# Expert phase of the MoE block: expert weights owned by a longer-lived object and prefetched during routing, and the per-block pipeline in run_experts split into halves

A Trainium2 kernel in raw Bass, reviewed for correctness before it was run.

## The reference

~~~python
import jax, jax.numpy as jnp
from jax import lax
import numpy as np
D_MODEL = 1024
BATCH = 1
SEQ = 2048
DEPTH = 1
CHUNK = 64
MIX_WIDTH = D_MODEL
HEAD_DIM = 64
SB_WIDTH = MIX_WIDTH // 2
SB_HEADS = SB_WIDTH // HEAD_DIM
RW_WIDTH = MIX_WIDTH - SB_WIDTH
RW_HEADS = RW_WIDTH // HEAD_DIM
DECAY_LORA = 32
AAA_LORA = 32
GATE_LORA = 96
Q_BLOCK = 128
SB_COLS = 3 * SB_WIDTH
RW_COLS = 3 * RW_WIDTH + DECAY_LORA + AAA_LORA + GATE_LORA
IN_COLS = SB_COLS + RW_COLS
N_GROUPS = 4
EXPERTS_PER_GROUP = 8
N_EXPERTS = N_GROUPS * EXPERTS_PER_GROUP
TOP_K = 2
D_EXPERT = 512
EXPERT_BLOCK = 128
NORM_EPS = 1e-6
LN_X_EPS = 64e-5
kernel_name = 'hybrid_stickbreak_rwkv7_hmoe_block'
def rms_norm(x, gain):
    xf = x.astype(jnp.float32)
    y = xf * lax.rsqrt(jnp.mean(xf * xf, axis=-1, keepdims=True) + NORM_EPS)
    return (y * gain.astype(jnp.float32)).astype(x.dtype)
def stick_breaking_attention(q, k, v):
    S, d = q.shape[2], q.shape[3]
    scale = d ** -0.5
    outs = []
    for blk in range(S // Q_BLOCK):
        t0 = blk * Q_BLOCK
        end = t0 + Q_BLOCK
        z = jnp.einsum('bhtd,bhsd->bhts', q[:, :, t0:end], k[:, :, :end]).astype(jnp.float32) * scale
        t_idx = t0 + jnp.arange(Q_BLOCK)[:, None]
        s_idx = jnp.arange(end)[None, :]
        causal = s_idx < t_idx
        log_keep = jnp.where(causal, jax.nn.log_sigmoid(-z), 0.0)
        suffix = lax.cumsum(log_keep, axis=3, reverse=True)
        after = jnp.concatenate([suffix[..., 1:], jnp.zeros_like(suffix[..., :1])], axis=-1)
        weights = jnp.where(causal, jnp.exp(jax.nn.log_sigmoid(z) + after), 0.0)
        outs.append(jnp.einsum('bhts,bhsd->bhtd', weights.astype(v.dtype), v[:, :, :end]))
    return jnp.concatenate(outs, axis=2)
def token_shift(p, mu):
    prev = jnp.pad(p, ((0, 0), (1, 0), (0, 0)))[:, :-1]
    return p + (prev - p) * mu
def rwkv7_time_mix(p, mu, w0, w_up, a0, a_up, g_up, k_k, k_a, r_k, ln_w, ln_b):
    B, S, _ = p.shape
    f32 = jnp.float32
    pf = token_shift(p.astype(f32), mu.astype(f32))
    c = RW_WIDTH
    r = pf[..., :c]
    k = pf[..., c:2 * c]
    v = pf[..., 2 * c:3 * c]
    wd = pf[..., 3 * c:3 * c + DECAY_LORA]
    ad = pf[..., 3 * c + DECAY_LORA:3 * c + DECAY_LORA + AAA_LORA]
    gd = pf[..., 3 * c + DECAY_LORA + AAA_LORA:]
    w = -jax.nn.softplus(-(w0.astype(f32) + jnp.tanh(wd) @ w_up.astype(f32))) - 0.5
    decay = jnp.exp(-jnp.exp(w))
    a = jax.nn.sigmoid(a0.astype(f32) + ad @ a_up.astype(f32))
    g = jax.nn.sigmoid(gd) @ g_up.astype(f32)
    heads = lambda t: t.reshape(B, S, RW_HEADS, HEAD_DIM)
    r, k, v, decay, a = heads(r), heads(k), heads(v), heads(decay), heads(a)
    kk = k * k_k.astype(f32).reshape(RW_HEADS, HEAD_DIM)
    kk = kk / jnp.maximum(jnp.sqrt(jnp.sum(kk * kk, axis=-1, keepdims=True)), 1e-12)
    k = k * (1.0 + (a - 1.0) * k_a.astype(f32).reshape(RW_HEADS, HEAD_DIM))
    xs = tuple(jnp.moveaxis(t, 1, 0) for t in (r, decay, k, v, -kk, kk * a))
    def step(state, inp):
        r_t, w_t, k_t, v_t, a_t, b_t = inp
        sa = jnp.einsum('bhvk,bhk->bhv', state, a_t)
        state = (state * w_t[:, :, None, :] + sa[..., None] * b_t[:, :, None, :]
                 + v_t[..., None] * k_t[:, :, None, :])
        return state, jnp.einsum('bhvk,bhk->bhv', state, r_t)
    state0 = jnp.zeros((B, RW_HEADS, HEAD_DIM, HEAD_DIM), f32)
    _, y = lax.scan(step, state0, xs)
    y = jnp.moveaxis(y, 0, 1)
    mean = jnp.mean(y, axis=-1, keepdims=True)
    var = jnp.mean(jnp.square(y - mean), axis=-1, keepdims=True)
    yn = ((y - mean) * lax.rsqrt(var + LN_X_EPS) * ln_w.astype(f32).reshape(RW_HEADS, HEAD_DIM)
          + ln_b.astype(f32).reshape(RW_HEADS, HEAD_DIM))
    bonus = jnp.sum(r * k * r_k.astype(f32), axis=-1, keepdims=True) * v
    out = (yn + bonus).reshape(B, S, c) * g
    return out.astype(p.dtype)
def hierarchical_moe(h, w_rg, w_re, w_g, w_u, w_d):
    B, S, D = h.shape
    hf = h.reshape(-1, D)
    n_tok = B * S
    group_logits = (hf @ w_rg).astype(jnp.float32)
    group_prob = jax.nn.softmax(group_logits, axis=-1)
    group_idx = jnp.argmax(group_logits, axis=-1).astype(jnp.int32)
    group_gate = jnp.take_along_axis(group_prob, group_idx[:, None], axis=-1)
    exp_logits = (hf @ w_re).astype(jnp.float32).reshape(n_tok, N_GROUPS, EXPERTS_PER_GROUP)
    in_group = jnp.take_along_axis(exp_logits, group_idx[:, None, None], axis=1)[:, 0]
    top_p, top_i = lax.top_k(jax.nn.softmax(in_group, axis=-1), TOP_K)
    gates = group_gate * top_p / jnp.sum(top_p, axis=-1, keepdims=True)
    eid = (group_idx[:, None] * EXPERTS_PER_GROUP + top_i.astype(jnp.int32)).reshape(-1)
    n_slot = n_tok * TOP_K
    order = jnp.argsort(eid).astype(jnp.int32)
    sorted_eid = eid[order]
    counts = jnp.zeros((N_EXPERTS,), jnp.int32).at[eid].add(1)
    padded = (counts + EXPERT_BLOCK - 1) // EXPERT_BLOCK * EXPERT_BLOCK
    pad_end = jnp.cumsum(padded).astype(jnp.int32)
    pad_start = pad_end - padded
    start = jnp.cumsum(counts).astype(jnp.int32) - counts
    dest_sorted = pad_start[sorted_eid] + jnp.arange(n_slot, dtype=jnp.int32) - start[sorted_eid]
    slot_dest = jnp.zeros((n_slot,), jnp.int32).at[order].set(dest_sorted)
    n_rows = (n_slot + EXPERT_BLOCK - 1) // EXPERT_BLOCK * EXPERT_BLOCK + N_EXPERTS * EXPERT_BLOCK
    n_blocks = n_rows // EXPERT_BLOCK
    token_of_slot = jnp.arange(n_slot, dtype=jnp.int32) // TOP_K
    buf = jnp.zeros((n_rows, D), h.dtype).at[slot_dest].set(hf[token_of_slot])
    block_start = jnp.arange(n_blocks, dtype=jnp.int32) * EXPERT_BLOCK
    block_eid = jnp.minimum(jnp.sum((pad_end[None, :] <= block_start[:, None]).astype(jnp.int32), axis=1),
                            N_EXPERTS - 1)
    def expert_block(args):
        xb, e = args
        return (jax.nn.silu(xb @ w_g[e]) * (xb @ w_u[e])) @ w_d[e]
    out = lax.map(expert_block, (buf.reshape(n_blocks, EXPERT_BLOCK, D), block_eid)).reshape(n_rows, D)
    y = jnp.sum(out[slot_dest].reshape(n_tok, TOP_K, D) * gates[..., None].astype(h.dtype), axis=1)
    return y.reshape(B, S, D)
def setup_inputs(seed: int = 0) -> dict:
    key = jax.random.key(seed)
    ks = jax.random.split(key, 24)
    L = DEPTH
    f32 = jnp.float32
    nrm = lambda k, shape: jax.random.normal(k, shape, f32)
    lin = lambda k, shape, fan_in: nrm(k, shape) * fan_in ** -0.5
    return {
        'x': nrm(ks[0], (BATCH, SEQ, D_MODEL)),
        'norm1_gain': 1.0 + 0.1 * nrm(ks[1], (L, D_MODEL)),
        'w_in': lin(ks[2], (L, D_MODEL, IN_COLS), D_MODEL),
        'sb_q_gain': 1.0 + 0.1 * nrm(ks[3], (L, HEAD_DIM)),
        'sb_k_gain': 1.0 + 0.1 * nrm(ks[4], (L, HEAD_DIM)),
        'rw_shift_mu': jax.random.uniform(ks[5], (L, RW_COLS), f32),
        'rw_w0': jax.random.uniform(ks[6], (L, RW_WIDTH), f32, minval=-6.5, maxval=-1.5),
        'rw_w_up': 0.1 * lin(ks[7], (L, DECAY_LORA, RW_WIDTH), DECAY_LORA),
        'rw_a0': 0.1 * nrm(ks[8], (L, RW_WIDTH)),
        'rw_a_up': lin(ks[9], (L, AAA_LORA, RW_WIDTH), AAA_LORA),
        'rw_g_up': lin(ks[10], (L, GATE_LORA, RW_WIDTH), GATE_LORA),
        'rw_k_k': 0.85 + 0.05 * nrm(ks[11], (L, RW_WIDTH)),
        'rw_k_a': 1.0 + 0.05 * nrm(ks[12], (L, RW_WIDTH)),
        'rw_r_k': 0.1 * nrm(ks[13], (L, RW_HEADS, HEAD_DIM)),
        'rw_ln_w': 1.0 + 0.1 * nrm(ks[14], (L, RW_WIDTH)),
        'rw_ln_b': 0.02 * nrm(ks[15], (L, RW_WIDTH)),
        'w_out': lin(ks[16], (L, MIX_WIDTH, D_MODEL), MIX_WIDTH),
        'norm2_gain': 1.0 + 0.1 * nrm(ks[17], (L, D_MODEL)),
        'w_router_group': lin(ks[18], (L, D_MODEL, N_GROUPS), D_MODEL),
        'w_router_expert': lin(ks[19], (L, D_MODEL, N_EXPERTS), D_MODEL),
        'w_exp_gate': lin(ks[20], (L, N_EXPERTS, D_MODEL, D_EXPERT), D_MODEL),
        'w_exp_up': lin(ks[21], (L, N_EXPERTS, D_MODEL, D_EXPERT), D_MODEL),
        'w_exp_down': lin(ks[22], (L, N_EXPERTS, D_EXPERT, D_MODEL), D_EXPERT),
    }
def reference(x, norm1_gain, w_in, sb_q_gain, sb_k_gain, rw_shift_mu, rw_w0, rw_w_up, rw_a0,
              rw_a_up, rw_g_up, rw_k_k, rw_k_a, rw_r_k, rw_ln_w, rw_ln_b, w_out, norm2_gain,
              w_router_group, w_router_expert, w_exp_gate, w_exp_up, w_exp_down):
    B, S, _ = x.shape
    for l in range(DEPTH):
        h = rms_norm(x, norm1_gain[l])
        proj = h @ w_in[l]
        sb = proj[..., :SB_COLS]
        q = rms_norm(sb[..., :SB_WIDTH].reshape(B, S, SB_HEADS, HEAD_DIM), sb_q_gain[l]).transpose(0, 2, 1, 3)
        k = rms_norm(sb[..., SB_WIDTH:2 * SB_WIDTH].reshape(B, S, SB_HEADS, HEAD_DIM), sb_k_gain[l]).transpose(0, 2, 1, 3)
        v = sb[..., 2 * SB_WIDTH:].reshape(B, S, SB_HEADS, HEAD_DIM).transpose(0, 2, 1, 3)
        sb_out = stick_breaking_attention(q, k, v).transpose(0, 2, 1, 3).reshape(B, S, SB_WIDTH)
        rw_out = rwkv7_time_mix(proj[..., SB_COLS:], rw_shift_mu[l], rw_w0[l], rw_w_up[l], rw_a0[l],
                                rw_a_up[l], rw_g_up[l], rw_k_k[l], rw_k_a[l], rw_r_k[l],
                                rw_ln_w[l], rw_ln_b[l])
        mix = jnp.concatenate([sb_out, rw_out], axis=-1)
        x = x + mix @ w_out[l]
        h2 = rms_norm(x, norm2_gain[l])
        x = x + hierarchical_moe(h2, w_router_group[l], w_router_expert[l],
                                 w_exp_gate[l], w_exp_up[l], w_exp_down[l])
    return x
_drawn_inputs = setup_inputs
def setup_inputs(seed=0):
    import zlib
    import numpy as np
    out = dict(_drawn_inputs(seed))
    spreads = {}
    factors = {'rw_w_up': 7.651, 'rw_ln_b': 3.108}
    for name, (base, spread) in spreads.items():
        noise = np.random.default_rng([zlib.crc32(name.encode()), seed]).standard_normal(out[name].shape)
        drawn = base * np.exp(spread * noise) if base else spread * noise
        out[name] = __import__('jax').numpy.asarray(drawn.astype(out[name].dtype))
    for name, factor in factors.items():
        out[name] = (out[name] * factor).astype(out[name].dtype)
    return out
~~~

## The kernel before

This version passed the check below.

Parts that the change does not touch are left out, as marked.

~~~python
from contextlib import ExitStack
import concourse.bass as bass
from concourse import mybir
F32 = mybir.dt.float32
I32 = mybir.dt.int32
U32 = mybir.dt.uint32
ALU = mybir.AluOpType
ACT = mybir.ActivationFunctionType
AX_X = mybir.AxisListType.X
P = 128
SEQ, D = 2048, 1024
NT = SEQ // P
KT = D // P
HD = 64
SBW = D // 2
SB_COLS = 3 * SBW
LW, LA, LG = 32, 32, 96
RW_COLS = 3 * SBW + LW + LA + LG
IN_COLS = SB_COLS + RW_COLS
PAIRS = SBW // P
N_GROUPS, PER_GROUP = 4, 8
NE = N_GROUPS * PER_GROUP
FF = 512
MAX_BLOCKS = 2 * SEQ // P + NE
TABLE = MAX_BLOCKS + SEQ // P + 1
NORM_EPS, LN_X_EPS = 1e-6, 64e-5
EXP_HALF = 0.6065306597126334
class Program:
    def __init__(self, nc, stack):
        self.stack = stack
        self.gates_passed = [stack.enter_context(nc.semaphore(f"gates_passed_{e}")) for e in "sp act pe dve pool".split()]
CREDIT = 16
# ... lines 33 to 38 left out
def makers(nc, ctx, program):
    def sb(name, shape, dt=F32):
        return ctx.enter_context(nc.sbuf_tensor(name, shape, dt))
    def pb(name, shape):
        return ctx.enter_context(nc.psum_tensor(name, shape, F32))
    def sem(name):
        return program.stack.enter_context(nc.semaphore(name))
# ... lines 46 to 51 left out
def project_tokens(nc, program, h_all, x, norm1_gain, w_in, sb_q_gain, sb_k_gain, qT_dram, kT_dram, v_dram):
    with ExitStack() as ctx:
# ... lines 54 to 94 left out
        with nc.Block() as block:
            @block.sync
            def _(sp):
                def load(t, s):
                    sp.dma_start(x_t[:, s, :], x[0, bass.ds(t * P, P), :]).then_inc(x_loaded[s], 16)
                def store(t, s):
# ... lines 101 to 122 left out
            def _(pool):
                pool.memset(eps[:, :], NORM_EPS)
                identity(pool, ident[:, :]).then_inc(consts, 1)
                pool.drain()
                pool.sem_inc(consts, 1)
                with pool.Fori(0, NT // 2) as i:
                    for s in range(2):
                        t = i * 2 + s
                        pool.wait_ge(h_ready, CREDIT + t * 2 + 2)
                        pool.sem_inc(on_pool, 1)
                        pool.tensor_copy(h_all[:, :, bass.ds(t * P, P)], hT[:, s, :, :]).then_inc(h_kept, 1)
            def tile_pairs(eng, one_tile):
                for s in range(2):
# ... lines 136 to 142 left out
            def _(act):
# ... lines 144 to 149 left out
                def copy_turned(t):
                    act.wait_ge(qk_turned, CREDIT + t + 1)
                    act.wait_ge(stored, CREDIT + t * 48)
                    for half in range(2):
                        act.copy(qkT[:, 4 * half:4 * half + 4, :], qkT_ps[:, 4 * half:4 * half + 4, :]).then_inc(qkT_ready, 1)
                def one_tile(t, s, first, last):
                    for part in range(3):
# ... lines 157 to 162 left out
                        act.wait_ge(projected, t * 3 + part + 1)
                        act.copy(qkv[:, s, part, :], qkv_ps[:, part, :]).then_inc(qkv_copied, 1)
                    act.wait_ge(qk_summed, t + 1)
                    act.activation(qk_root[:, :], qk_sum[:, :], ACT.Sqrt, bias=eps[:, :], scale=1.0 / HD).then_inc(qk_rooted, 1)
# ... lines 167 to 180 left out
            def _(dve):
# ... lines 182 to 186 left out
                def keep_h(t, s):
                    dve.wait_ge(x_turned, t + 1)
                    dve.wait_ge(h_kept, t + 1)
                    for half in range(2):
                        ks = slice(4 * half, 4 * half + 4)
                        dve.tensor_tensor(hT[:, s, ks, :], xT_ps[:, ks, :],
                                          gain[:, ks].unsqueeze(2).to_broadcast([P, 4, P]), ALU.mult).then_inc(h_ready, 1)
                def one_tile(t, s, first, last):
                    if not last:
# ... lines 196 to 216 left out
                for half in range(2):
                    ks = slice(4 * half, 4 * half + 4)
                    dve.tensor_tensor(hT[:, 0, ks, :], xT_ps[:, ks, :],
                                      gain[:, ks].unsqueeze(2).to_broadcast([P, 4, P]), ALU.mult).then_inc(h_ready, 1)
                scale_x(1, 1)
                tile_pairs(dve, one_tile)
            @block.tensor
            def _(pe):
                def turn_x(t, s):
                    pe.wait_ge(scaled, CREDIT + t + 1)
                    pe.wait_ge(h_ready, CREDIT + t * 2)
                    for k in range(KT):
                        done = pe.transpose(xT_ps[:, k, :], x_t[:, s, k * P:(k + 1) * P], ident[:, :])
# ... lines 230 to 236 left out
                def one_tile(t, s, first, last):
                    pe.wait_ge(h_ready, CREDIT + t * 2 + 2)
                    for part in range(3):
                        pe.wait_ge(qkv_copied, CREDIT + t * 3 - 2 + part)
# ... lines 241 to 252 left out
def project_channels(nc, program, h_all, w_in, rw_shift_mu, pT_dram):
    with ExitStack() as ctx:
        sb, pb, sem = makers(nc, ctx, program)
        NFULL = RW_COLS // P
        REST = RW_COLS - NFULL * P
        LOOPED = NFULL // 2 * 2
        GT = 512
        NG = SEQ // GT
# ... lines 261 to 275 left out
        NCH = NFULL + 1
        give_credit(nc, mixed)
        with nc.Block() as block:
            @block.sync
            def _(sp):
                def load(c, s, width=P):
                    src = w_in[0, :, bass.ds(c * P + SB_COLS, width)].rearrange("(k p) c -> p k c", p=P)
                    sp.dma_start(w[:, s, :, 0:width], src).then_inc(w_loaded[s], 16)
                def store(c, s, width=P):
                    sp.wait_ge(mixed, CREDIT + c + 1)
# ... lines 286 to 320 left out
            def _(act):
                act.sem_inc(copied, 2 * NG)
                act.wait_ge(zeroed, 1)
                def chunk(c, s, n, width=P):
                    act.wait_ge(mixed, CREDIT + c)
                    for g in range(NG):
                        act.wait_ge(projected, c * NG + g + 1)
                        act.copy(p_raw[0:width, 1 + g * GT:1 + (g + 1) * GT], p_ps[0:width, s, g, :]).then_inc(copied, 1)
                with act.Fori(0, LOOPED // 2) as i:
                    for s in range(2):
# ... lines 331 to 352 left out
def stick_breaking(nc, program, qT_dram, kT_dram, v_dram, mixT_dram):
    with ExitStack() as ctx:
        sb, pb, sem = makers(nc, ctx, program)
        CH = 512
        SLOTS = 3
        ZR = 3
        SCALE = HD ** -0.5
# ... lines 360 to 362 left out
        NU, NCH = len(units), first[-1]
# ... lines 364 to 394 left out
        with nc.Block() as block:
            @block.sync
            def _(sp):
                with sp.Fori(0, PAIRS) as j:
# ... lines 399 to 402 left out
                    for t in range(NT):
                        sp.wait_ge(oT_copied, CREDIT + j * NT + t + 1)
                        sp.dma_start(mixT_dram[bass.ds(j * P, P), t * P:(t + 1) * P], oT_sb[:, t % 2, :]).then_inc(stored[t % 2], 16)
                for s in range(2):
                    sp.wait_ge(stored[s], CREDIT + 16 * PAIRS * NT // 2)
            @block.tensor
            def _(pe):
# ... lines 410 to 438 left out
                def turn_out(j, t):
                    pe.wait_ge(o_copied, CREDIT + j * NT + t + 1)
                    pe.wait_ge(oT_copied, CREDIT + j * NT + t)
                    pe.transpose(oT_ps, o_sb[:, :], ident[:, :]).then_inc(o_turned, 1)
                with pe.Fori(0, PAIRS) as j:
                    pe.wait_ge(qkv_loaded, j * 48 + 48)
# ... lines 445 to 459 left out
            def _(act):
                def copy_out(j, t):
                    act.wait_ge(weighed, CREDIT + j * NCH + first[2 * t + 2])
                    act.wait_ge(o_turned, CREDIT + j * NT + t)
                    act.copy(o_sb[:, :], o_ps[t % 2]).then_inc(o_copied, 1)
                def copy_turned(j, t):
                    act.wait_ge(o_turned, CREDIT + j * NT + t + 1)
                    if t >= 2:
                        act.wait_ge(stored[t % 2], CREDIT + j * (8 * NT) + 16 * (t // 2))
                    else:
                        act.wait_ge(stored[t % 2], CREDIT + j * (8 * NT))
                    act.copy(oT_sb[:, t % 2, :], oT_ps).then_inc(oT_copied, 1)
                with act.Fori(0, PAIRS) as j:
                    for u, (t, h) in enumerate(units):
# ... lines 474 to 478 left out
                        for c in range(n_chunks[u]):
# ... lines 480 to 483 left out
                            act.activation(keep[:, u % SLOTS, cols], z_ps[n % ZR][:, 0:w], ACT.Sigmoid, scale=-SCALE)
                            act.activation(take[:, u % SLOTS, cols], z_ps[n % ZR][:, 0:w], ACT.Sigmoid, scale=SCALE).then_inc(z_read, 1)
                    copy_out(j, NT - 2)
                    copy_turned(j, NT - 3)
# ... lines 488 to 491 left out
            def _(pool):
                identity(pool, ident[:, :]).then_inc(consts, 1)
                def mask(j, u):
                    t, slot = units[u][0], u % SLOTS
# ... lines 496 to 502 left out
                def weight(j, u):
                    t, slot = units[u][0], u % SLOTS
                    L = (t + 1) * P
# ... lines 506 to 514 left out
            def _(dve):
                def scan(j, u):
                    t, slot = units[u][0], u % SLOTS
                    L = (t + 1) * P
# ... lines 519 to 532 left out
class Stream:
    def __init__(self, p, sb, pb):
        C, NC, GT = HD, 512 // HD, 512
# ... lines 536 to 557 left out
def time_mixing(nc, program, w0, w_up, a0, a_up, g_up, k_k, k_a, r_k, ln_w, ln_b, pT_dram, mixT_dram):
    with ExitStack() as ctx:
        sb, pb, sem = makers(nc, ctx, program)
        C = HD
        GT = 512
        NG, NC = SEQ // GT, GT // C
        HC = NC // 2
        LEVELS = (2, 4, 8, 16, 32)
        NL = len(LEVELS)
        LORA = 3 * SBW
# ... lines 568 to 593 left out
        N_CONSTS = 2
        N_WEIGHTS = 10 * 2
# ... lines 596 to 604 left out
        with nc.Block() as block:
            @block.sync
            def _(sp):
                def load_lora(g):
                    ts = bass.ds(g * GT, GT)
                    sp.dma_start(wd[:, :], pT_dram[LORA:LORA + LW, ts]).then_inc(lora_loaded, 16)
                    sp.dma_start(ad[:, :], pT_dram[LORA + LW:LORA + LW + LA, ts]).then_inc(lora_loaded, 16)
                    sp.dma_start(gd[:, :], pT_dram[LORA + LW + LA:LORA + LW + LA + LG, ts]).then_inc(lora_loaded, 16)
                def load(st, i, g):
                    for a in range(3):
                        sp.dma_start(st.rkv[:, a, :], pT_dram[bass.ds((i * 2 + st.p) * P + a * SBW, P), bass.ds(g * GT, GT)]).then_inc(loaded[st.p], 16)
                def store(st, i, g, n):
                    sp.wait_ge(out_ready, CREDIT + at(n, st))
                    sp.dma_start(mixT_dram[bass.ds((i * 2 + st.p) * P + SBW, P), bass.ds(g * GT, GT)], st.outp[:, :]).then_inc(stored[st.p], 16)
                with sp.Fori(0, N2) as i:
                    sp.wait_ge(out_ready, CREDIT + i * (2 * NG))
                    for st in streams:
                        cols = bass.ds((i * 2 + st.p) * P, P)
                        sp.dma_start(st.w_up[:, :], w_up[0, :, cols]).then_inc(weights, 16)
                        sp.dma_start(st.a_up[:, :], a_up[0, :, cols]).then_inc(weights, 16)
                        sp.dma_start(st.g_up[:, :], g_up[0, :, cols]).then_inc(weights, 16)
                        for x, vec in enumerate((w0[0], a0[0], k_k[0], k_a[0], r_k[0].rearrange("h d -> (h d)"), ln_w[0], ln_b[0])):
                            sp.dma_start(st.vecs[:, x:x + 1], vec[cols].unsqueeze(1)).then_inc(weights, 16)
                    load_lora(0)
                    for st in streams:
# ... lines 630 to 689 left out
            def _(act):
                act.wait_ge(consts, N_CONSTS)
                with act.Fori(0, N2) as i:
                    act.wait_ge(weights, i * (16 * N_WEIGHTS) + 16 * N_WEIGHTS)
                    act.sem_inc(on_act, 1)
                    with act.Fori(0, NG) as g:
# ... lines 696 to 711 left out
                        for st in streams:
                            act.wait_ge(turnedA_done, at(n, st))
                            act.copy(two_sb(st.tok[:, 0:2, :, :]), two(st.QA)).then_inc(tokA_ready, 1)
                            act.wait_ge(turnedB_done, at(n, st))
                            act.copy(two_sb(st.tok[:, 2:4, :, :]), two(st.QB)).then_inc(tokB_ready, 1)
                        for x in range(NL):
                            for st in streams:
                                act.wait_ge(T_done, at(n, st, NL, x))
                                act.copy(st.T1[:, :, :].rearrange("p (b h) c -> p b (h c)", b=2), st.QB[:, :, 0:256]).then_inc(T_ready, 1)
                        for st in streams:
                            act.wait_ge(GW_done, at(n, st))
                            act.copy(two_sb(st.GW[:, :, :, :]), two(st.QB)).then_inc(GW_ready, 1)
                        for c in range(NC):
                            for st in streams:
                                act.wait_ge(sa_done, at(n, st, NC, c))
                                act.copy(st.SA[0:C, :], st.QA[0:C, 0, 0:C]).then_inc(saA_ready, 1)
                        for st in streams:
                            act.wait_ge(y_done, at(n, st))
                            for h in range(2):
                                hs = slice(h * C, (h + 1) * C)
# ... lines 732 to 835 left out
            def _(pe):
                HS = [slice(0, C), slice(C, P)]
# ... lines 838 to 852 left out
                def group(i, g):
# ... lines 854 to 915 left out
                    for c in range(NC):
# ... lines 917 to 927 left out
                        for st in streams:
# ... lines 929 to 938 left out
                            if c == NC - 1:
                                done.then_inc(y_done, 1)
                    for st in streams:
                        pe.wait_ge(S_ready, i * (2 + NG * NC * 2) + at(g, st, NC, NC))
                        pe.sem_inc(on_pe, 1)
                        pe.wait_ge(y_ready, at(n, st))
                        pe.sem_inc(on_pe, 1)
                        mm(st.QA[:, 0, :], head_ones[:, :], st.y[:, :]).then_inc(mean_done, 1)
                    for st in streams:
                        pe.wait_ge(centred_ready, at(n, st))
                        pe.sem_inc(on_pe, 1)
                        mm(st.QA[:, 1, :], head_ones[:, :], st.t2[:, :]).then_inc(var_done, 1)
                pe.wait_ge(consts, N_CONSTS)
                with pe.Fori(0, N2) as i:
                    pe.wait_ge(weights, i * (16 * N_WEIGHTS) + 16 * N_WEIGHTS)
                    pe.sem_inc(on_pe, 1)
                    with pe.Fori(0, NG) as g:
                        group(i, g)
def mix_out_and_route(nc, program, E_all, ranks, gates, totals, x, w_out, norm2_gain, w_rg, w_re, mixT_dram, x1_dram, h2_dram):
    with ExitStack() as ctx:
        sb, pb, sem = makers(nc, ctx, program)
        NL = N_GROUPS + NE
        w_sb = sb("wo_sb", [P, KT, D])
        w_r = sb("w_r", [P, KT, NL])
        gain = sb("gain2", [P, D])
        mixT = sb("mixT_t", [P, 2, KT, P])
        x_t = sb("x_t5", [P, 2, D])
        h2 = sb("h2_t", [P, 2, D])
        h2T = sb("h2T", [P, KT, P])
        squares = sb("squares5", [P, D])
        ssum, root, rstd = [sb(n, [P, 1]) for n in ("ssum5", "root5", "rstd5")]
        eps = sb("eps5", [P, 1])
        ident = sb("ident5", [P, P])
        earlier = sb("earlier", [P, P])
        ones = sb("ones5", [P, P])
# ... lines 974 to 985 left out
        E = sb("E", [P, 2, 2, NE])
# ... lines 987 to 1002 left out
        with nc.Block() as block:
            @block.sync
            def _(sp):
                def load(t, s):
                    sp.dma_start(mixT[:, s, :, :], mixT_v[:, :, bass.ds(t * P, P)]).then_inc(loaded[s], 16)
                    sp.dma_start(x_t[:, s, :], x[0, bass.ds(t * P, P), :]).then_inc(loaded[s], 16)
                def store(t, s):
                    sp.wait_ge(h2_ready, t + 1)
                    sp.dma_start(x1_dram[bass.ds(t * P, P), :], x_t[:, s, :]).then_inc(stored[s], 16)
                    sp.dma_start(h2_dram[bass.ds(t * P, P), :], h2[:, s, :]).then_inc(stored[s], 16)
                load(0, 0)
                load(1, 1)
                sp.dma_start(w_sb[:, :, :], w_out[0].rearrange("(k p) c -> p k c", p=P)).then_inc(weights, 16)
                sp.dma_start(w_r[:, :, 0:N_GROUPS], w_rg[0].rearrange("(k p) c -> p k c", p=P)).then_inc(weights, 16)
                sp.dma_start(w_r[:, :, N_GROUPS:NL], w_re[0].rearrange("(k p) c -> p k c", p=P)).then_inc(weights, 16)
                sp.dma_start(gain[:, :], norm2_gain[0, :].partition_broadcast(P)).then_inc(weights, 16)
                with sp.Fori(0, NT // 2 - 1) as i:
                    for s in range(2):
                        t = i * 2 + s
                        store(t, s)
                        sp.wait_ge(stored[s], i * 32 + 32)
                        load(t + 2, s)
                for s in range(2):
                    store(NT - 2 + s, s)
                for s in range(2):
                    sp.wait_ge(stored[s], 16 * NT)
            @block.gpsimd
            def _(pool):
                identity(pool, ident[:, :])
                pool.memset(eps[:, :], NORM_EPS)
                pool.memset(ones[:, :], 1.0)
# ... lines 1034 to 1089 left out
            def _(act):
                act.wait_ge(consts, 1)
                with act.Fori(0, NT // 2) as i:
                    for s in range(2):
# ... lines 1094 to 1098 left out
                        act.wait_ge(turned, t + 1)
                        act.copy(h2T[:, :, :], hT_ps[:, :, :]).then_inc(hT_copied, 1)
                        act.wait_ge(routed_group, CREDIT + t + 1)
                        act.activation(gexp[:, :], gl8[:, 0:N_GROUPS], ACT.Exp, bias=negmax[:, :], accum_out=gsum[:, :])
# ... lines 1103 to 1107 left out
            def _(dve):
# ... lines 1109 to 1115 left out
                def one_tile(t, s, n, first, last):
# ... lines 1117 to 1120 left out
                    dve.drain()
                    dve.scalar_tensor_tensor(h2[:, s, :], x_t[:, s, :], rstd[:, :], gain[:, :], ALU.mult, ALU.mult).then_inc(h2_ready, 1)
                    if not first:
                        finish(t - 1, 1 - s)
# ... lines 1125 to 1169 left out
                dve.drain()
def place_slots(nc, program, E_all, ranks, totals, n_blocks, first_block, row_slot):
    with ExitStack() as ctx:
        sb, pb, sem = makers(nc, ctx, program)
# ... lines 1174 to 1185 left out
        with nc.Block() as block:
# ... lines 1187 to 1202 left out
            def _(sp):
                sp.wait_ge(consts, 1)
                sp.dma_start(row_slot.rearrange("(p c) o -> p (c o)", p=P), spare[:, :]).then_inc(cleared, 16)
            @block.vector
            def _(dve):
# ... lines 1208 to 1229 left out
                dve.drain()
                dve.tensor_tensor(row[:, :], row[:, :], ranks[:, :], ALU.add)
                dve.drain()
                dve.tensor_copy(row_i[:, :], row[:, :])
                dve.drain()
                dve.tensor_scalar(block_i[:, :], row_i[:, :], P.bit_length() - 1, None, ALU.arith_shift_right)
                dve.tensor_scalar(part_i[:, :], row_i[:, :], P - 1, None, ALU.bitwise_and)
                dve.drain()
                dve.tensor_copy(block_f[:, :], block_i[:, :])
                dve.tensor_copy(part_f[:, :], part_i[:, :])
                dve.drain()
                dve.scalar_tensor_tensor(row[:, :], part_f[:, :], float(TABLE), block_f[:, :], ALU.mult, ALU.add)
                dve.drain()
                dve.tensor_copy(cell[:, :], row[:, :])
                dve.drain()
                dve.sem_inc(placed, 1)
def run_experts(nc, program, n_blocks, first_block, row_slot, w_g, w_u, w_d, h2_dram, y_dram):
    with ExitStack() as ctx:
        sb, pb, sem = makers(nc, ctx, program)
        FT = FF // P
        wg = sb("wg", [P, 2, KT, FF])
        wu = sb("wu", [P, 2, KT, FF])
        wd = sb("wd7", [P, 2, FT, D])
        slot_all = sb("slot_all", [P, TABLE], I32)
        tok_all = sb("tok_all", [P, TABLE], I32)
        tok = sb("tok7", [P, 1], I32)
        slot = sb("slot7", [P, 1], I32)
        xg = sb("xg", [P, D])
        xT = sb("xT", [P, KT, P])
        sil = sb("sil", [P, FF])
        h = sb("h7", [P, FF])
        hT = sb("hT7", [P, FT, P])
        y = sb("y7", [P, D])
        ident = sb("ident7", [P, P])
        xT_ps = pb("xT_ps7", [P, KT, P])
        g_ps = pb("g_ps7", [P, FF])
        u_ps = pb("u_ps7", [P, FF])
        hT_ps = pb("hT_ps7", [P, FT, P])
        y_ps = pb("y_ps7", [P, D])
        names = """consts slots_loaded tok_ready gathered turned xT_ready g_done u_done silu_ready h_ready h_turned hT_ready
            y_done y_copied expert_done stored y_free""".split()
        (consts, slots_loaded, tok_ready, gathered, turned, xT_ready, g_done, u_done, silu_ready, h_ready, h_turned, hT_ready,
         y_done, y_copied, expert_done, stored, y_free) = [sem(f"p7_{n}") for n in names]
        gu_loaded = [sem(f"p7_gu_loaded{s}") for s in range(2)]
        d_loaded = [sem(f"p7_d_loaded{s}") for s in range(2)]
        on_sp, on_act, on_pe, on_dve, on_pool = program.gates_passed
        def blocks_of(eng, e):
            count = eng.value_load(n_blocks[0:1, bass.ds(e, 1)], min_val=1, max_val=SEQ // P)
            start = eng.value_load(first_block[0:1, bass.ds(e, 1)], min_val=0, max_val=MAX_BLOCKS - 1)
            return count, start
        give_credit(nc, h_ready, h_turned, silu_ready, y_free, y_copied)
        with nc.Block() as block:
            @block.sync
            def _(sp):
                def load(e, s):
                    for dst, src in ((wg, w_g), (wu, w_u)):
                        sp.dma_start(dst[:, s, :, :], src[0, bass.ds(e, 1), :, :].rearrange("o (p k) f -> p (o k) f", p=P)).then_inc(gu_loaded[s], 16)
                    sp.dma_start(wd[:, s, :, :], w_d[0, bass.ds(e, 1), :, :].rearrange("o (p k) f -> p (o k) f", p=P)).then_inc(d_loaded[s], 16)
                sp.dma_start(slot_all[:, :], row_slot.rearrange("(p b) o -> p (b o)", p=P)).then_inc(slots_loaded, 16)
                def pass_stores(e):
                    count, start = blocks_of(sp, e)
                    with sp.Fori(0, count) as i:
                        sp.wait_ge(stored, (start + i) * 16 + 16)
                        sp.sem_inc(y_free, 1)
                load(0, 0)
                load(1, 1)
                with sp.Fori(0, NE // 2 - 1) as i2:
                    for s in range(2):
                        e = i2 * 2 + s
                        pass_stores(e)
                        sp.wait_ge(expert_done, e + 1)
                        load(e + 2, s)
                for e in (NE - 2, NE - 1):
                    pass_stores(e)
            @block.gpsimd
            def _(pool):
                identity(pool, ident[:, :])
                pool.drain()
                pool.sem_inc(consts, 1)
                pool.wait_ge(tok_ready, 1)
                def gather(b):
                    pool.tensor_copy(tok[:, :], tok_all[:, bass.ds(b, 1)])
                    pool.drain()
                    pool.indirect_dma_start(out=xg[:, :], out_offset=None, in_=h2_dram[:, :],
                                            in_offset=bass.IndirectOffsetOnAxis(ap=tok[:, 0:1], axis=0)).then_inc(gathered, 16)
                gather(0)
                pool.wait_ge(turned, 1)
                gather(1)
                with pool.Fori(0, NE) as e:
                    count, start = blocks_of(pool, e)
                    with pool.Fori(0, count) as i:
# ... lines 1321 to 1329 left out
                        pool.sem_inc(on_pool, 1)
                        pool.indirect_dma_start(out=y_dram[:, :], out_offset=bass.IndirectOffsetOnAxis(ap=slot[:, 0:1], axis=0),
                                                in_=y[:, :], in_offset=None).then_inc(stored, 16)
                pool.drain()
            @block.tensor
            def _(pe):
                def turn(b):
                    pe.wait_ge(gathered, b * 16 + 16)
                    for k in range(KT):
                        last = pe.transpose(xT_ps[:, k, :], xg[:, :].rearrange("t (p k) -> t k p", k=KT)[:, k, :], ident[:, :])
                    last.then_inc(turned, 1)
                def one_block(b, s):
                    pe.wait_ge(xT_ready, b * 2 + 2)
                    pe.wait_ge(silu_ready, CREDIT + b)
                    for k in range(KT):
                        last = pe.matmul(g_ps[:, :], xT[:, k, :], wg[:, s, k, :], start=(k == 0), stop=(k == KT - 1))
                    last.then_inc(g_done, 1)
                    pe.wait_ge(h_ready, CREDIT + b)
                    for k in range(KT):
                        last = pe.matmul(u_ps[:, :], xT[:, k, :], wu[:, s, k, :], start=(k == 0), stop=(k == KT - 1))
                    last.then_inc(u_done, 1)
                    turn(b + 1)
                    pe.wait_ge(h_ready, CREDIT + b + 1)
                    for f in range(FT):
                        last = pe.transpose(hT_ps[:, f, :], h[:, :].rearrange("t (p f) -> t f p", f=FT)[:, f, :], ident[:, :])
                    last.then_inc(h_turned, 1)
                    pe.wait_ge(hT_ready, b + 1)
                    pe.wait_ge(y_copied, CREDIT + b * 2)
                    for half in range(2):
                        for f in range(FT):
                            last = pe.matmul(y_ps[:, half * 512:(half + 1) * 512], hT[:, f, :], wd[:, s, f, half * 512:(half + 1) * 512],
                                             start=(f == 0), stop=(f == FT - 1))
                        last.then_inc(y_done, 1)
                pe.wait_ge(consts, 1)
                turn(0)
                with pe.Fori(0, NE // 2) as i2:
                    for s in range(2):
                        e = i2 * 2 + s
                        count, start = blocks_of(pe, e)
                        pe.wait_ge(gu_loaded[s], i2 * 32 + 32)
                        pe.wait_ge(d_loaded[s], i2 * 16 + 16)
                        pe.sem_inc(on_pe, 1)
                        with pe.Fori(0, count) as i:
                            one_block(start + i, s)
                        pe.drain()
                        pe.sem_inc(expert_done, 1)
            @block.scalar
            def _(act):
                def copy_xT(b):
                    act.wait_ge(turned, b + 1)
                    act.copy(xT[:, 0:KT // 2, :], xT_ps[:, 0:KT // 2, :]).then_inc(xT_ready, 1)
                copy_xT(0)
                with act.Fori(0, NE) as e:
                    count, start = blocks_of(act, e)
                    with act.Fori(0, count) as i:
                        b = start + i
                        act.wait_ge(g_done, b + 1)
                        act.wait_ge(h_ready, CREDIT + b)
                        act.activation(sil[:, :], g_ps[:, :], ACT.Silu).then_inc(silu_ready, 1)
                        act.wait_ge(u_done, b + 1)
                        copy_xT(b + 1)
                        act.wait_ge(h_turned, CREDIT + b + 1)
                        act.copy(hT[:, :, :], hT_ps[:, :, :]).then_inc(hT_ready, 1)
                        act.wait_ge(y_done, b * 2 + 1)
                        act.wait_ge(y_free, CREDIT + b)
                        act.copy(y[:, 0:512], y_ps[:, 0:512]).then_inc(y_copied, 1)
            @block.vector
            def _(dve):
                def copy_xT(b):
                    dve.wait_ge(turned, b + 1)
                    dve.tensor_copy(xT[:, KT // 2:KT, :], xT_ps[:, KT // 2:KT, :]).then_inc(xT_ready, 1)
                dve.wait_ge(slots_loaded, 16)
                dve.tensor_scalar(tok_all[:, :], slot_all[:, :], 2 * SEQ - 1, None, ALU.min)
                dve.drain()
                dve.tensor_scalar(tok_all[:, :], tok_all[:, :], 1, None, ALU.arith_shift_right).then_inc(tok_ready, 1)
                copy_xT(0)
                with dve.Fori(0, NE) as e:
                    count, start = blocks_of(dve, e)
                    with dve.Fori(0, count) as i:
                        b = start + i
                        dve.wait_ge(u_done, b + 1)
                        dve.wait_ge(silu_ready, CREDIT + b + 1)
                        dve.wait_ge(h_turned, CREDIT + b)
                        dve.tensor_tensor(h[:, :], sil[:, :], u_ps[:, :], ALU.mult).then_inc(h_ready, 1)
                        copy_xT(b + 1)
                        dve.wait_ge(y_done, b * 2 + 2)
                        dve.wait_ge(y_free, CREDIT + b)
                        dve.tensor_copy(y[:, 512:1024], y_ps[:, 512:1024]).then_inc(y_copied, 1)
def combine(nc, program, gates, x1_dram, y_dram, out):
    with ExitStack() as ctx:
        sb, pb, sem = makers(nc, ctx, program)
        rows = sb("rows8", [P, 2, 2, D])
        x1 = sb("x1_8", [P, 2, D])
        gate_t = sb("gate_t", [P, 2, 2])
        loaded = [sem(f"p8_loaded{s}") for s in range(2)]
        stored = [sem(f"p8_stored{s}") for s in range(2)]
        summed = sem("p8_summed")
        on_sp, on_act, on_pe, on_dve, on_pool = program.gates_passed
        y_tiles = y_dram[0:2 * SEQ, :].rearrange("(t k) d -> t (k d)", k=2)
        with nc.Block() as block:
            @block.sync
            def _(sp):
                def load(t, s):
                    sp.dma_start(x1[:, s, :], x1_dram[bass.ds(t * P, P), :]).then_inc(loaded[s], 16)
                    sp.dma_start(rows[:, s, :, :].rearrange("p k d -> p (k d)"), y_tiles[bass.ds(t * P, P), :]).then_inc(loaded[s], 16)
                def store(t, s):
                    sp.wait_ge(summed, t + 1)
                    sp.dma_start(out[0, bass.ds(t * P, P), :], x1[:, s, :]).then_inc(stored[s], 16)
                load(0, 0)
                load(1, 1)
# ... lines 1440 to 1450 left out
            def _(dve):
                with dve.Fori(0, NT // 2) as i:
                    for s in range(2):
# ... lines 1454 to 1458 left out
                        dve.drain()
                        dve.scalar_tensor_tensor(x1[:, s, :], rows[:, s, 1, :], gate_t[:, s, 1:2], rows[:, s, 0, :], ALU.mult, ALU.add).then_inc(summed, 1)
def hybrid_block(nc, x, norm1_gain, w_in, sb_q_gain, sb_k_gain, rw_shift_mu, rw_w0, rw_w_up, rw_a0, rw_a_up, rw_g_up,
                 rw_k_k, rw_k_a, rw_r_k, rw_ln_w, rw_ln_b, w_out, norm2_gain, w_router_group, w_router_expert,
                 w_exp_gate, w_exp_up, w_exp_down, out):
    def dram(name, shape, dt=F32):
        return nc.dram_tensor(name, shape, dt, kind="Internal").ap()
    qT, kT, v = dram("qT", (SBW, SEQ)), dram("kT", (SBW, SEQ)), dram("v", (SEQ, SBW))
    pT = dram("pT", (RW_COLS, SEQ))
    mixT = dram("mixT", (D, SEQ))
    x1, h2 = dram("x1", (SEQ, D)), dram("h2", (SEQ, D))
    row_slot = dram("row_slot", (TABLE * P, 1), I32)
    y = dram("y", (2 * SEQ + TABLE * P, D))
    with ExitStack() as stack:
        program = Program(nc, stack)
        with nc.sbuf_tensor("h_all", [P, KT, SEQ], F32) as h_all:
            project_tokens(nc, program, h_all, x, norm1_gain, w_in, sb_q_gain, sb_k_gain, qT, kT, v)
            project_channels(nc, program, h_all, w_in, rw_shift_mu, pT)
        stick_breaking(nc, program, qT, kT, v, mixT)
        time_mixing(nc, program, rw_w0, rw_w_up, rw_a0, rw_a_up, rw_g_up, rw_k_k, rw_k_a, rw_r_k, rw_ln_w, rw_ln_b, pT, mixT)
        with ExitStack() as ctx:
            sb, _, _ = makers(nc, ctx, program)
            gates = sb("gates", [P, 2 * NT])
            n_blocks, first_block = sb("n_blocks", [P, NE], I32), sb("first_block", [P, NE], I32)
            with ExitStack() as routing:
                sb, _, _ = makers(nc, routing, program)
                E_all, ranks, totals = sb("E_all", [P, 2 * NT, NE]), sb("ranks", [P, 2 * NT]), sb("totals", [P, NE])
                mix_out_and_route(nc, program, E_all, ranks, gates, totals, x, w_out, norm2_gain, w_router_group, w_router_expert, mixT, x1, h2)
                place_slots(nc, program, E_all, ranks, totals, n_blocks, first_block, row_slot)
            run_experts(nc, program, n_blocks, first_block, row_slot, w_exp_gate, w_exp_up, w_exp_down, h2, y)
            combine(nc, program, gates, x1, y, out)
_INPUTS = ("x norm1_gain w_in sb_q_gain sb_k_gain rw_shift_mu rw_w0 rw_w_up rw_a0 rw_a_up rw_g_up rw_k_k rw_k_a rw_r_k "
           "rw_ln_w rw_ln_b w_out norm2_gain w_router_group w_router_expert w_exp_gate w_exp_up w_exp_down").split()
def kernel(**inputs):
    import concourse.bacc as bacc
    import numpy as np
    from concourse.bass_utils import run_bass_kernel_spmd
    nc = bacc.Bacc("TRN2", target_bir_lowering=False, num_devices=1)
    arrays, aps = {}, []
    for name in _INPUTS:
        a = np.ascontiguousarray(inputs[name])
        arrays[f"in_{name}"] = a
        aps.append(nc.dram_tensor(f"in_{name}", a.shape, mybir.dt.from_np(a.dtype), kind="ExternalInput").ap())
    out = nc.dram_tensor("out", (1, SEQ, D), F32, kind="ExternalOutput").ap()
# ... lines 1503 to 1506 left out
~~~

## The change

The weight buffers of the experts move into an `ExpertWeights` object that lives across routing and the expert phase, so the first two experts' weights load while `mix_out_and_route` runs. Inside `run_experts` the up projection, the gating product, the transpose of `h` and the down projection are split into two halves, so TensorE, ScalarE and VectorE overlap within one block. `w_d` is loaded with rows ordered `(f p)`, which lets each transpose take a contiguous 128-column slice of `h`. `u_ps` gets one bank per half so VectorE can read one half while TensorE fills the other.

~~~diff
--- before.py
+++ after.py
@@ -953,9 +953,23 @@
                     pe.wait_ge(weights, i * (16 * N_WEIGHTS) + 16 * N_WEIGHTS)
                     pe.sem_inc(on_pe, 1)
                     with pe.Fori(0, NG) as g:
                         group(i, g)
-def mix_out_and_route(nc, program, E_all, ranks, gates, totals, x, w_out, norm2_gain, w_rg, w_re, mixT_dram, x1_dram, h2_dram):
+class ExpertWeights:
+    def __init__(self, nc, ctx, program, w_g, w_u, w_d):
+        sb, _, sem = makers(nc, ctx, program)
+        self.dram = (w_g, w_u, w_d)
+        self.wg = sb("wg", [P, 2, KT, FF])
+        self.wu = sb("wu", [P, 2, KT, FF])
+        self.wd = sb("wd7", [P, 2, FF // P, D])
+        self.gu_loaded = [sem(f"gu_loaded{s}") for s in range(2)]
+        self.d_loaded = [sem(f"d_loaded{s}") for s in range(2)]
+    def load(self, sp, e, s):
+        w_g, w_u, w_d = self.dram
+        for to, src in ((self.wg, w_g), (self.wu, w_u)):
+            sp.dma_start(to[:, s, :, :], src[0, bass.ds(e, 1), :, :].rearrange("o (p k) f -> p (o k) f", p=P)).then_inc(self.gu_loaded[s], 16)
+        sp.dma_start(self.wd[:, s, :, :], w_d[0, bass.ds(e, 1), :, :].rearrange("o (f p) d -> p (o f) d", p=P)).then_inc(self.d_loaded[s], 16)
+def mix_out_and_route(nc, program, E_all, ranks, gates, totals, x, w_out, norm2_gain, w_rg, w_re, experts, mixT_dram, x1_dram, h2_dram):
     with ExitStack() as ctx:
         sb, pb, sem = makers(nc, ctx, program)
         NL = N_GROUPS + NE
         w_sb = sb("wo_sb", [P, KT, D])
@@ -1015,8 +1029,10 @@
                 sp.dma_start(w_sb[:, :, :], w_out[0].rearrange("(k p) c -> p k c", p=P)).then_inc(weights, 16)
                 sp.dma_start(w_r[:, :, 0:N_GROUPS], w_rg[0].rearrange("(k p) c -> p k c", p=P)).then_inc(weights, 16)
                 sp.dma_start(w_r[:, :, N_GROUPS:NL], w_re[0].rearrange("(k p) c -> p k c", p=P)).then_inc(weights, 16)
                 sp.dma_start(gain[:, :], norm2_gain[0, :].partition_broadcast(P)).then_inc(weights, 16)
+                experts.load(sp, 0, 0)
+                experts.load(sp, 1, 1)
                 with sp.Fori(0, NT // 2 - 1) as i:
                     for s in range(2):
                         t = i * 2 + s
                         store(t, s)
@@ -1242,15 +1258,15 @@
                 dve.drain()
                 dve.tensor_copy(cell[:, :], row[:, :])
                 dve.drain()
                 dve.sem_inc(placed, 1)
-def run_experts(nc, program, n_blocks, first_block, row_slot, w_g, w_u, w_d, h2_dram, y_dram):
+def run_experts(nc, program, n_blocks, first_block, row_slot, experts, h2_dram, y_dram):
     with ExitStack() as ctx:
         sb, pb, sem = makers(nc, ctx, program)
         FT = FF // P
-        wg = sb("wg", [P, 2, KT, FF])
-        wu = sb("wu", [P, 2, KT, FF])
-        wd = sb("wd7", [P, 2, FT, D])
+        FH = FF // 2
+        wg, wu, wd = experts.wg, experts.wu, experts.wd
+        gu_loaded, d_loaded = experts.gu_loaded, experts.d_loaded
         slot_all = sb("slot_all", [P, TABLE], I32)
         tok_all = sb("tok_all", [P, TABLE], I32)
         tok = sb("tok7", [P, 1], I32)
         slot = sb("slot7", [P, 1], I32)
@@ -1262,17 +1278,15 @@
         y = sb("y7", [P, D])
         ident = sb("ident7", [P, P])
         xT_ps = pb("xT_ps7", [P, KT, P])
         g_ps = pb("g_ps7", [P, FF])
-        u_ps = pb("u_ps7", [P, FF])
+        u_ps = pb("u_ps7", [P, 2, 512])
         hT_ps = pb("hT_ps7", [P, FT, P])
         y_ps = pb("y_ps7", [P, D])
         names = """consts slots_loaded tok_ready gathered turned xT_ready g_done u_done silu_ready h_ready h_turned hT_ready
             y_done y_copied expert_done stored y_free""".split()
         (consts, slots_loaded, tok_ready, gathered, turned, xT_ready, g_done, u_done, silu_ready, h_ready, h_turned, hT_ready,
          y_done, y_copied, expert_done, stored, y_free) = [sem(f"p7_{n}") for n in names]
-        gu_loaded = [sem(f"p7_gu_loaded{s}") for s in range(2)]
-        d_loaded = [sem(f"p7_d_loaded{s}") for s in range(2)]
         on_sp, on_act, on_pe, on_dve, on_pool = program.gates_passed
         def blocks_of(eng, e):
             count = eng.value_load(n_blocks[0:1, bass.ds(e, 1)], min_val=1, max_val=SEQ // P)
             start = eng.value_load(first_block[0:1, bass.ds(e, 1)], min_val=0, max_val=MAX_BLOCKS - 1)
@@ -1280,26 +1294,20 @@
         give_credit(nc, h_ready, h_turned, silu_ready, y_free, y_copied)
         with nc.Block() as block:
             @block.sync
             def _(sp):
-                def load(e, s):
-                    for dst, src in ((wg, w_g), (wu, w_u)):
-                        sp.dma_start(dst[:, s, :, :], src[0, bass.ds(e, 1), :, :].rearrange("o (p k) f -> p (o k) f", p=P)).then_inc(gu_loaded[s], 16)
-                    sp.dma_start(wd[:, s, :, :], w_d[0, bass.ds(e, 1), :, :].rearrange("o (p k) f -> p (o k) f", p=P)).then_inc(d_loaded[s], 16)
                 sp.dma_start(slot_all[:, :], row_slot.rearrange("(p b) o -> p (b o)", p=P)).then_inc(slots_loaded, 16)
                 def pass_stores(e):
                     count, start = blocks_of(sp, e)
                     with sp.Fori(0, count) as i:
                         sp.wait_ge(stored, (start + i) * 16 + 16)
                         sp.sem_inc(y_free, 1)
-                load(0, 0)
-                load(1, 1)
                 with sp.Fori(0, NE // 2 - 1) as i2:
                     for s in range(2):
                         e = i2 * 2 + s
                         pass_stores(e)
                         sp.wait_ge(expert_done, e + 1)
-                        load(e + 2, s)
+                        experts.load(sp, e + 2, s)
                 for e in (NE - 2, NE - 1):
                     pass_stores(e)
             @block.gpsimd
             def _(pool):
@@ -1343,24 +1351,33 @@
                     pe.wait_ge(silu_ready, CREDIT + b)
                     for k in range(KT):
                         last = pe.matmul(g_ps[:, :], xT[:, k, :], wg[:, s, k, :], start=(k == 0), stop=(k == KT - 1))
                     last.then_inc(g_done, 1)
-                    pe.wait_ge(h_ready, CREDIT + b)
-                    for k in range(KT):
-                        last = pe.matmul(u_ps[:, :], xT[:, k, :], wu[:, s, k, :], start=(k == 0), stop=(k == KT - 1))
-                    last.then_inc(u_done, 1)
+                    pe.wait_ge(h_ready, CREDIT + b * 2)
+                    for half in range(2):
+                        for k in range(KT):
+                            last = pe.matmul(u_ps[:, half, 0:FH], xT[:, k, :], wu[:, s, k, half * FH:(half + 1) * FH],
+                                             start=(k == 0), stop=(k == KT - 1))
+                        last.then_inc(u_done, 1)
+                    def turn_h(half):
+                        pe.wait_ge(h_ready, CREDIT + b * 2 + half + 1)
+                        for f in range(2 * half, 2 * half + 2):
+                            done = pe.transpose(hT_ps[:, f, :], h[:, f * P:(f + 1) * P], ident[:, :])
+                        done.then_inc(h_turned, 1)
+                    turn_h(0)
                     turn(b + 1)
-                    pe.wait_ge(h_ready, CREDIT + b + 1)
-                    for f in range(FT):
-                        last = pe.transpose(hT_ps[:, f, :], h[:, :].rearrange("t (p f) -> t f p", f=FT)[:, f, :], ident[:, :])
-                    last.then_inc(h_turned, 1)
-                    pe.wait_ge(hT_ready, b + 1)
+                    pe.wait_ge(hT_ready, b * 2 + 1)
+                    turn_h(1)
                     pe.wait_ge(y_copied, CREDIT + b * 2)
-                    for half in range(2):
-                        for f in range(FT):
-                            last = pe.matmul(y_ps[:, half * 512:(half + 1) * 512], hT[:, f, :], wd[:, s, f, half * 512:(half + 1) * 512],
-                                             start=(f == 0), stop=(f == FT - 1))
-                        last.then_inc(y_done, 1)
+                    for fh in range(2):
+                        if fh == 1:
+                            pe.wait_ge(hT_ready, b * 2 + 2)
+                        for half in range(2):
+                            for f in range(2 * fh, 2 * fh + 2):
+                                last = pe.matmul(y_ps[:, half * 512:(half + 1) * 512], hT[:, f, :], wd[:, s, f, half * 512:(half + 1) * 512],
+                                                 start=(f == 0), stop=(f == FT - 1))
+                            if fh == 1:
+                                last.then_inc(y_done, 1)
                 pe.wait_ge(consts, 1)
                 turn(0)
                 with pe.Fori(0, NE // 2) as i2:
                     for s in range(2):
@@ -1383,14 +1400,15 @@
                     count, start = blocks_of(act, e)
                     with act.Fori(0, count) as i:
                         b = start + i
                         act.wait_ge(g_done, b + 1)
-                        act.wait_ge(h_ready, CREDIT + b)
+                        act.wait_ge(h_ready, CREDIT + b * 2)
                         act.activation(sil[:, :], g_ps[:, :], ACT.Silu).then_inc(silu_ready, 1)
-                        act.wait_ge(u_done, b + 1)
+                        act.wait_ge(h_turned, CREDIT + b * 2 + 1)
+                        act.copy(hT[:, 0:2, :], hT_ps[:, 0:2, :]).then_inc(hT_ready, 1)
                         copy_xT(b + 1)
-                        act.wait_ge(h_turned, CREDIT + b + 1)
-                        act.copy(hT[:, :, :], hT_ps[:, :, :]).then_inc(hT_ready, 1)
+                        act.wait_ge(h_turned, CREDIT + b * 2 + 2)
+                        act.copy(hT[:, 2:4, :], hT_ps[:, 2:4, :]).then_inc(hT_ready, 1)
                         act.wait_ge(y_done, b * 2 + 1)
                         act.wait_ge(y_free, CREDIT + b)
                         act.copy(y[:, 0:512], y_ps[:, 0:512]).then_inc(y_copied, 1)
             @block.vector
@@ -1406,12 +1424,14 @@
                 with dve.Fori(0, NE) as e:
                     count, start = blocks_of(dve, e)
                     with dve.Fori(0, count) as i:
                         b = start + i
-                        dve.wait_ge(u_done, b + 1)
                         dve.wait_ge(silu_ready, CREDIT + b + 1)
-                        dve.wait_ge(h_turned, CREDIT + b)
-                        dve.tensor_tensor(h[:, :], sil[:, :], u_ps[:, :], ALU.mult).then_inc(h_ready, 1)
+                        dve.wait_ge(h_turned, CREDIT + b * 2)
+                        for half in range(2):
+                            cols = slice(half * FH, (half + 1) * FH)
+                            dve.wait_ge(u_done, b * 2 + half + 1)
+                            dve.tensor_tensor(h[:, cols], sil[:, cols], u_ps[:, half, 0:FH], ALU.mult).then_inc(h_ready, 1)
                         copy_xT(b + 1)
                         dve.wait_ge(y_done, b * 2 + 2)
                         dve.wait_ge(y_free, CREDIT + b)
                         dve.tensor_copy(y[:, 512:1024], y_ps[:, 512:1024]).then_inc(y_copied, 1)
@@ -1479,14 +1499,15 @@
         with ExitStack() as ctx:
             sb, _, _ = makers(nc, ctx, program)
             gates = sb("gates", [P, 2 * NT])
             n_blocks, first_block = sb("n_blocks", [P, NE], I32), sb("first_block", [P, NE], I32)
+            experts = ExpertWeights(nc, ctx, program, w_exp_gate, w_exp_up, w_exp_down)
             with ExitStack() as routing:
                 sb, _, _ = makers(nc, routing, program)
                 E_all, ranks, totals = sb("E_all", [P, 2 * NT, NE]), sb("ranks", [P, 2 * NT]), sb("totals", [P, NE])
-                mix_out_and_route(nc, program, E_all, ranks, gates, totals, x, w_out, norm2_gain, w_router_group, w_router_expert, mixT, x1, h2)
+                mix_out_and_route(nc, program, E_all, ranks, gates, totals, x, w_out, norm2_gain, w_router_group, w_router_expert, experts, mixT, x1, h2)
                 place_slots(nc, program, E_all, ranks, totals, n_blocks, first_block, row_slot)
-            run_experts(nc, program, n_blocks, first_block, row_slot, w_exp_gate, w_exp_up, w_exp_down, h2, y)
+            run_experts(nc, program, n_blocks, first_block, row_slot, experts, h2, y)
             combine(nc, program, gates, x1, y, out)
 _INPUTS = ("x norm1_gain w_in sb_q_gain sb_k_gain rw_shift_mu rw_w0 rw_w_up rw_a0 rw_a_up rw_g_up rw_k_k rw_k_a rw_r_k "
            "rw_ln_w rw_ln_b w_out norm2_gain w_router_group w_router_expert w_exp_gate w_exp_up w_exp_down").split()
 def kernel(**inputs):
~~~

## The check

The check is the build for the chip, then a run in the instruction-level simulator with its race detector on. The run must end, and the outputs must be finite and agree with the reference within bounds. The ways it can end:

A. it passes
B. a data race: two accesses to the same memory (SBUF, PSUM or DRAM) that nothing orders, a PSUM bank conflict among them
C. a semaphore race: a wait that different increments can meet, or an increment or clear that is not ordered with a wait and can change what the wait sees
D. deadlock or hang: instructions wait on each other for ever, whether the build finds the cycle, the simulator stops, or the run times out
E. NaN or inf turns up in an output or on the way
F. wrong values: finite, but they differ from the reference by more than the check allows
G. a read of memory that was never written or still holds another tile's data, or an access out of bounds
H. the build refuses the kernel: no space, an operand or instruction that the hardware rules do not allow, or a check of the builder such as low-precision accumulation
I. the chip stops the program with an error

## The review, before the run

**Layout.** `wd[p, f, :]` now holds row `f*128+p` of `w_d`. `hT[p, f, t]` comes from `h[:, f * P:(f + 1) * P]`, which is the same index. The merged dim `(o f)` has consistent strides (4·128·1024 = 512·1024). Safe.

**Space.** The three weight tensors take 96 KiB per partition. PSUM in `run_experts` is xT 2 + g 1 + u 2 + hT 1 + y 2 = 8 banks, exactly full.

**u_ps.** PE writes after `pe.wait_ge(h_ready, CREDIT + b * 2)`, when both products of block b-1 are done. DVE reads half 0 after `u_done` 2b+1 while PE fills half 1 in another bank. Safe.

**hT_ps, one shared bank.** PE could collide with ACT here, but `pe.wait_ge(hT_ready, b * 2 + 1)` precedes `turn_h(1)`. `hT_ready` 2b+2 precedes the second part of the y matmuls, and so the next block's `turn_h(0)`. Safe.

**h and sil.** DVE rewrites `h` after `h_turned` CREDIT+2b. ACT rewrites `sil` after `h_ready` CREDIT+2b. Two increments per block match every doubled wait.

**hT and xT in SBUF.** ACT dropped its `u_done` wait, but `turned` ≥ b+2 comes from transposes that PE issues after both u groups. The Trainium skill's TensorE page says matmuls complete in program order. Safe.

**y_ps.** Two accumulation groups are open at once, in different banks. `start` falls only on f=0 and `y_done` still rises twice per block. Safe under the PSUM page's zero-region rule.

**Deadlock.** ACT goes silu, hT half 0, xT, hT half 1, y. PE goes g, u, `turn_h(0)`, `turn(b+1)`, `turn_h(1)`, y. DVE goes both products, xT, y. No cycle appears.

**Prefetch semaphores.** Experts 0 and 1 raise `gu_loaded[s]` to 32 and `d_loaded[s]` to 16 during routing. PE waits for exactly these, and later loads follow `expert_done`. Safe.

**Reuse of SBUF across phases: least trust.** Moving the weights out of `run_experts` moves what `combine` lands on. Before, `wg` was allocated first, so `combine`'s 24 KiB (`rows8`, `x1_8`) lay wholly on `wg`, whose loads had all been waited for. Now `rows8` starts where `slot_all` started. The tables take about 0.7 KiB, so `xg` occupies roughly 0.7–4.7 KiB. `rows[:, 0]` covers 0–8 KiB, hence all of `xg`.

The gather into `xg` runs ahead. `gather(0)` and `gather(1)` precede the loop, and `TABLE` = 81 = 63+15+2+1 fits a `gather(b + 2)` inside it; those loop lines are not shown. With B blocks, the last gather is number B+1. PE's last `turn(b + 1)` waits only for gather B.

After the loops, Pool runs `pool.drain()` with no wait on `gathered`. After its expert loop SP waits only on `stored`. No visible wait covers the final gather's write of `xg` by its own increment.

`combine`'s SP then issues `load(0, 0)` into the same bytes. The later scatter on the Pool queue completes first and is waited for, but the DMA page says DMAs on one queue are not ordered, and whether draining Pool also completes its DMAs is not shown. In time the gather has surely landed, so values would be right, but a happens-before detector can report two unordered DMA writes. The previous layout hid this. What could close it is a wait in the unseen Pool lines, or a detector that orders one queue's DMAs or counts the drain.

**Numerics.** Only the summation order of the down projection changes. Fine.

Chances: A 0.41, B 0.47, C 0.03, D 0.03, E 0.01, F 0.02, G 0.01, H 0.02, I 0.00.

Forecast: B

## The result

The version passed the check.

## Which parts matter

Each of these was run through the same check:

- the change without its part at lines 1266 to 1287 (from `u_ps = pb("u_ps7", [P, FF])`) of the kernel before: was refused by the build ("IndexError: too many indices for AP: access pattern is 2-dimensional, but 3 were indexed /   line 1515, in hybrid_block: run_experts(nc, program, n_blocks, first_block, row_slot, experts, h2, y) /   line 1348, in run_experts: @block.tensor")
- the change without its part at lines 1347 to 1392 (from `pe.wait_ge(h_ready, CREDIT + b)`) of the kernel before: was refused by the build ("AssertionError: matmul output free dimension mismatch: expected 512 (rhs free dimension), but got 1024 /   line 1499, in hybrid_block: run_experts(nc, program, n_blocks, first_block, row_slot, experts, h2, y) /   line 1342, in run_experts: @block.tensor")

## Why

The check passed, so the race detector, the reference comparison and the build all accepted the split pipeline. The main orderings can be read from the printed lines.

**u_ps.** The two halves are `u_ps[:, 0, :]` and `u_ps[:, 1, :]`, each 512 fp32 columns wide and so one bank each. VectorE reads half 0 after `u_done` 2b+1 while TensorE fills half 1 in another bank. Reuse in the next block is held by `pe.wait_ge(h_ready, CREDIT + b * 2)`, and each block raises `h_ready` twice. Both halves in one bank could have put a VectorE read and a TensorE write on that bank together (not run). The bank count is exactly eight: 2 + 1 + 2 + 1 + 2.

**hT_ps.** Its four 128-column slices share one bank. `turn_h(1)` would write there while ScalarE copies half 0, so `pe.wait_ge(hT_ready, b * 2 + 1)` stands between them. `pe.wait_ge(hT_ready, b * 2 + 2)` comes before the last down-projection matmuls, and therefore before the next block's `turn_h(0)`. Dropping the first wait would leave those two accesses to the bank unordered, and also the first down-projection matmuls' read of `hT[:, 0:2, :]` (not run).

**hT.** When ScalarE rewrites `hT[:, 0:2, :]` it has waited for `h_turned` at CREDIT + 2b + 1. That comes from a transpose that TensorE issues after all of the previous block's y matmuls, and matmuls complete in program order.

**xT.** ScalarE no longer waits for `u_done` before `copy_xT(b + 1)`. The wait on `turned` covers it, because `turn(b + 1)` follows both u groups on TensorE.

**y_ps.** With `fh` outermost, two accumulation groups are open at once, each in its own bank. `start=(f == 0)` falls once per group and clears bits in that group's own bank, so neither clears the other's bits. Two interleaved groups in one bank would have overwritten a partial sum (not run).

**Layout.** `wd` is now loaded as `(f p)`, and `h` is transposed in slices `h[:, f * P:(f + 1) * P]`. Both give row f·128+p. Half 0 of `h` thus holds f = 0 and 1 complete, which the split requires. Keeping the old `wd` order with these transposes would have given finite wrong values (not run).

**Weights.** Experts 0 and 1 raise `gu_loaded[s]` to 32 and `d_loaded[s]` to 16. TensorE waits for those values in the first trip of its expert loop. Later loads follow `expert_done`, raised after `pe.drain()`.

**Deadlock.** TensorE's order is `turn_h(0)`, `turn(b + 1)`, then the wait on `hT_ready`. ScalarE copies hT half 0 and then waits for `turned`. In the printed lines no engine waits for an increment that depends on a later step of that same engine, so no cycle appears.

The two runs with a part left out were refused by the build. They show that the shape of `u_ps` and the halved matmuls must change together. They say nothing about timing.

One place stays open. The weights now outlive `run_experts`, so if scoped allocation reuses freed space, `rows8` in `combine` lands on the bytes of `xg`. The look-ahead gather leaves one gather that `turn` never waits for, if the loop gathers `b + 2`. The detector reported nothing. No run shows whether a wait in the left-out Pool lines, the drain, the block's end or the detector's own model closes it.

## On a chip

If no wait names the last gather's own increment, the printed lines hold no direct wait that keeps it ahead of `combine`'s loads into the same bytes. The Trainium skill's page "DMA: Bandwidth & Descriptors" says that DMAs on one queue are not ordered by it and that the completion semaphore is the ordering to use. It also says that a semaphore increment lands after every earlier write from its SDMA engine, and that all 16 engines post one for a DMA issued from GpSimd. SP's wait on the last scatter's `stored` may therefore cover a gather issued before that scatter. Whether a direct wait exists is not shown, and no chip run is shown.

## The review in hindsight

The forecast was B and the version passed. The step that went wrong is putting the largest chance on a detector report, drawn from "No visible wait covers the final gather's write of `xg`".

That step stacked several things that were not established: that the loop gathers `b + 2`, that the allocator puts `rows8` on the bytes of `xg`, that neither `pool.drain()` nor the end of the block orders the gather, and that the detector compares two DMA writes in this way. The first rests on a sound count of `TABLE`, and the second is a likely inference. The last two had no line behind them. The lines that could have decided the matter are partly left out, so the suspicion itself was fair, and the review said that a hidden wait, or a detector that orders one queue's DMAs or counts the drain, could close it. Ranking it above a pass was the error.

The rest of the review holds. The bank count, the doubled `h_ready`, `h_turned` and `hT_ready` waits, the dropped `u_done` wait, the interleaved y groups and the `(f p)` layout were each closed by a line, and the pass agrees with them.

## What to carry to other kernels

When a stage is split into halves, recount how often each of its semaphores now rises per block and recheck each wait on it; here `u_done`, `h_ready`, `h_turned` and `hT_ready` doubled, while `y_done` did not. Give each half its own PSUM bank if another engine reads one half while TensorE writes the other; where the halves must share a bank, put a wait between the read and the next write. Change a weight's row order and the transpose that feeds it together. When a buffer's lifetime is moved, list what now lands on the freed bytes and find what ends each DMA into them (a wait on its completion semaphore does), since queue order alone does not.
